# A change to a kernel

A Trainium2 kernel in raw Bass. Each change is traced through the code before it is run; then its result is given, and at the end why.

## The inputs

From the reference program:

~~~python
D_MODEL = 1024
BATCH = 1
SEQ = 512
DEPTH = 1
CHUNK = 64
SGU_BLOCK = 128
D_A = 1024
A_GROUPS = 8
A_GROUP_DIM = D_A // A_GROUPS
D_B = 1024
POOL_WINDOWS = (2, 4, 8, 16)
B_GROUPS = len(POOL_WINDOWS)
B_GROUP_DIM = D_B // B_GROUPS
D_C = 1024
CONV_WIDTH = 3
N_BRANCH = 3
SPLIT_SIZES = (D_A, D_A, D_A, D_B, D_B, D_C, D_C, D_C, D_C, N_BRANCH * D_MODEL)
N_IN = sum(SPLIT_SIZES)
SPLIT_OFFSETS = tuple(int(o) for o in np.cumsum(SPLIT_SIZES)[:-1])
RMS_EPS = 1e-6
LN_EPS = 1e-5
DEPTH_2 = 2
N_EVEN = (DEPTH_2 + 1) // 2
N_ODD = DEPTH_2 // 2
EPS = 1e-6
W_A = 1024
S5_GROUP = 16
S5_GROUPS = W_A // S5_GROUP
S5_STATE = 64
S5_DT_MIN = 1e-3
S5_DT_MAX = 1e-1
W_B = 1024
CONV_K = 31
EV_INNER = W_A + W_B
EV_IN = 2 * W_A + 3 * W_B
GLA_HEADS = 4
GLA_DV = 2048
GLA_DK = GLA_DV // 2
GLA_HK = GLA_DK // GLA_HEADS
GLA_HV = GLA_DV // GLA_HEADS
GLA_LOWRANK = 16
GLA_TAU = 16.0
GLA_CHUNK = 64
OD_IN = 2 * GLA_DK + 2 * GLA_DV + GLA_LOWRANK
_drawn_inputs = setup_inputs
def setup_inputs(seed=0):
    out = dict(first_inputs(seed))
    for name, value in second_inputs(seed + 1).items():
        if name != "x":
            out[name + "_2"] = value
    return out
def setup_inputs(seed=0):
    import zlib
    import numpy as np
    out = dict(_drawn_inputs(seed))
    spreads = {}
    factors = {'sgu_ln_g': 4.017,
     'sgu_ln_b': 8.0,
     'sgu_b': 3.22,
     'pool_b': 8.0,
     'conv_b': 8.0,
     's5_lambda_re_2': 200.0,
     's5_b_glu_2': 8.0,
     'conv_ln_b_2': 3.204,
     's5_lambda_im_2': 28.376,
     's5_log_dt_2': 30.528,
     's5_b_re_2': 38.88,
     's5_b_im_2': 39.656,
     's5_c_re_2': 39.024,
     's5_c_im_2': 38.84}
    for name, (base, spread) in spreads.items():
        noise = np.random.default_rng([zlib.crc32(name.encode()), seed]).standard_normal(out[name].shape)
        drawn = base * np.exp(spread * noise) if base else spread * noise
        out[name] = __import__('jax').numpy.asarray(drawn.astype(out[name].dtype))
    for name, factor in factors.items():
        out[name] = (out[name] * factor).astype(out[name].dtype)
    return out
~~~

## The kernel

This version passes the check below. Parts that the changes do not touch are left out, as marked.

~~~python
from contextlib import ExitStack
import numpy as np
import concourse.bass as bass
from concourse import mybir
F32 = mybir.dt.float32
F32R = mybir.dt.float32r
U32 = mybir.dt.uint32
ALU = mybir.AluOpType
ACT = mybir.ActivationFunctionType
P = 128
SEQ = 512
D = 1024
KT = D // P
TT = SEQ // P
NC = 512
RING = 4
# ... lines 17 to 24 left out
S5_GROUP = 16
S5_STATE = 64
SEG, SEG_CH = 8, 16
T4 = 4
NCH = SEQ // T4
FB = 8
PAIRS = D // (2 * S5_GROUP)
HEADS = 4
HK = 256
HV = 512
LOWRANK = 16
# ... lines 36 to 47 left out
JOBS = []
def _add(name, chunks=0, side=0, a=0, d=0, lo=None):
    JOBS.append((name, chunks, side, a, d, lo))
# ... lines 51 to 60 left out
for _i in range(4):
    _add(f"w_t.{_i}", side=1, a=2, d=2)
# ... lines 63 to 69 stand in the diff
_section("w_a", d=4)
_section("b_z", a=4)
for _i in range(2):
# ... lines 73 to 87 left out
for _u in range(2):
    _add(f"s5_t.{_u}", side=1, a=4)
for _i in range(4):
# ... lines 91 to 95 left out
for _i in range(2):
    _add(f"s5_y.{_i}", side=1, a=4)
for _i in range(2):
# ... lines 99 to 112 left out
def chunks_before(name):
    return _sum(1, NAMES.index(name))
def used_after(name):
    return _sum(1, NAMES.index(name) + 1)
def side_after(name, k=0):
    i = NAMES.index(name)
    return _sum(2, i) + (k if k else JOBS[i][2])
def act_after(name, k=0):
    i = NAMES.index(name)
    return _sum(3, i) + (k if k else JOBS[i][3])
def dve_after(name, k=0):
    i = NAMES.index(name)
    return _sum(4, i) + (k if k else JOBS[i][4])
UNITS = [j[0] for j in JOBS if j[1]]
N_STATIC = _sum(1, len(JOBS))
# ... lines 128 to 136 left out
    before = 16 * (N_STATIC // RING) + 32
# ... lines 138 to 143 left out
        self.eng, self.sem, self.n, self.base = eng, sem, 0, 0
    def inc(self, instruction):
        instruction.then_inc(self.sem, 1)
        self.n += 1
        return self.n
    def wait(self, n=None):
        self.eng.wait_ge(self.sem, self.base + (self.n if n is None else n))
def three_branch_s5_gla_kernel(nc, a, out):
    ctx = ExitStack()
    with ctx:
        def sem(name):
            return ctx.enter_context(nc.semaphore(name))
# ... lines 156 to 167 left out
        def put(name, where, shape, dt=F32, skip=0):
            return nc.alloc_sbuf_tensor_at(name, [P, *shape], dt, offset=at[where] + skip, align_bytes=4)
        WR = put("WR", "WR", [RING, 2, NC])
        WH = put("WH", "WH", [RING, 2, NC], F32R)
        WL = put("WL", "WL", [RING, 2, NC], F32R)
        HH = put("HH", "HH", [KT, SEQ], F32R)
        HL = put("HL", "HL", [KT, SEQ], F32R)
        YH = put("YH", "YH", [KT, SEQ], F32R)
        YL = put("YL", "YL", [KT, SEQ], F32R)
# ... lines 177 to 179 left out
        XN0 = put("XN0", "R1", [TT, D])
        V = put("V", "R1", [TT, D])
        CH = put("CH", "R1", [KT, PPAD + SEQ])
        U = put("U", "R2", [KT, SEQ])
        X = put("X", "R3", [TT, D])
        WIN = put("WIN", "R3", [3, PPAD + SEQ])
        M = put("M", "R4", [KT, SEQ])
        XN1 = put("XN1", "R4", [TT, D])
# ... lines 188 to 194 left out
        PR = put("PR", "R6", [3, P])
        GRE = put("GRE", "YH", [PAIRS, 5, S5_GROUP])
# ... lines 197 to 202 stand in the diff
        PT = put("PT", "R3", [2, PAIRS, S5_GROUP])
# ... lines 204 to 208 left out
        MJ = put("MJ", "SMALL", [4], skip=192)
# ... lines 210 to 212 left out
        STAT = put("STAT", "SMALL", [4, 4], skip=272)
        BNA = put("BNA", "SMALL", [4, 2], skip=336)
        EPS = put("EPS", "SMALL", [2], skip=368)
# ... lines 216 to 222 left out
        X1 = put("X1", "R3", [TT, D])
# ... lines 224 to 226 left out
        XN2 = put("XN2", "R5", [TT, D])
# ... lines 228 to 233 left out
        TAB = put("TAB", "R6", [2, PAIRS, SEG_CH])
        LAM64 = put("LAM64", "R6", [3, PAIRS], skip=4096)
        Q0 = put("Q0", "R6", [2, PAIRS, SEG_CH // 2], skip=4608)
# ... lines 237 to 243 stand in the diff
        YO2 = put("YO2", "R2", [TT, D])
# ... lines 245 to 247 left out
        LWR = put("LWR", "R4", [KT, LOWRANK], skip=8192)
        LWH = put("LWH", "R4", [KT, P], F32R)
        LWL = put("LWL", "R4", [KT, P], F32R, skip=4096)
        QD = put("QD", "R4", [2, SEQ])
        KE = put("KE", "R4", [2, SEQ], skip=4096)
# ... lines 253 to 271 left out
        def bank(name, m):
            return PS[:, 4 * (NAMES.index(name) % 2) + m, :]
# ... lines 274 to 277 left out
        w_loaded = [sem(f"w_loaded{i}") for i in range(RING)]
        w_hi, w_lo, weights_used = sem("w_hi"), sem("w_lo"), sem("weights_used")
        banks_act, banks_dve, side_done = sem("banks_act"), sem("banks_dve"), sem("side_done")
        act_seq, dve_seq, pool_seq = sem("act_seq"), sem("dve_seq"), sem("pool_seq")
        h_hi, h_lo, y_hi, y_lo = sem("h_hi"), sem("h_lo"), sem("y_hi"), sem("y_lo")
        x_in, prm_in, lam_in, c_in, b_in, sg_in, ln_in, d_in, bs_in = (sem(n) for n in (
            "x_in_unused", "prm_in", "lam_in", "c_in", "b_in", "sg_in", "ln_in", "d_in", "bs_in"))
        pw_in, x_again, frow_in, wt_in, vt_in, t6_in, x1_out, x1_in, prow0_in = (sem(n) for n in (
# ... lines 286 to 292 stand in the diff
        m_acc, sq_used, ke_done = sem("m_acc"), sem("sq_used"), sem("ke_done")
        lam_exp, lam_ang, lam_sin, lam_den, lam_rec = (sem(n) for n in (
# ... lines 295 to 298 left out
        tmp_free = sem("tmp_free")
        ya_ready, d_ready, yb_ready, pads = sem("ya_ready"), sem("d_ready"), sem("yb_ready"), sem("pads")
        cpads = sem("cpads")
        x1_done, xn1, sq1, std1, sq2, std2 = (sem(n) for n in (
            "x1_done", "xn1", "sq1", "std1", "sq2", "std2"))
        states, conv_done = sem("states"), sem("conv_done")
        carried, states_fixed = sem("carried"), sem("states_fixed")
        ya_final, z_cent, z_sq, z_norm, z_act, ones_in = (sem(n) for n in (
            "ya_final", "z_cent", "z_sq", "z_norm", "z_act", "ones_in"))
        sq3, std3, x2_done, sq4, std4, xn2 = (sem(n) for n in ("sq3", "std3", "x2_done", "sq4", "std4", "xn2"))
        lw_in, lw_zero, lw_hi, lw_lo, gla_consts = (sem(n) for n in (
            "lw_in", "lw_zero", "lw_hi", "lw_lo", "gla_consts"))
# ... lines 311 to 317 left out
        g_read, ats_copied, on_done, y2_add = (sem(n) for n in (
            "g_read", "ats_copied", "on_done", "y2_add"))
        o_sq, o_std, o_f, o_hi, o_lo, rr_in, st_done = (sem(n) for n in (
            "o_sq", "o_std", "o_f", "o_hi", "o_lo", "rr_in", "st_done"))
        sq5, std5, fin, fin_out, prow1_in = sem("sq5"), sem("std5"), sem("fin"), sem("fin_out"), sem("prow1_in")
        def col(name, kt, n=1):
            c = 8 * VEC[name] + kt
            return PRM[:, c:c + n]
        def tokens(dram):
            return dram.rearrange("(t p) d -> p t d", p=P)
        def correction(b, ri, q, slot):
            seg = S[:, :, FB * b:FB * b + FB, :].rearrange("p r g (s j) -> p r g s j", j=SEG_CH)
            shape = [P, FB, SEG - 1, SEG_CH - 1]
            return (FIX[:, slot], seg[:, ri, :, 1:SEG, 0:SEG_CH - 1],
                    TAB[:, q, FB * b:FB * b + FB, 0:SEG_CH - 1].unsqueeze(2).to_broadcast(shape),
                    seg[:, ri ^ q, :, 0:SEG - 1, SEG_CH - 1:SEG_CH].to_broadcast(shape),
                    ALU.subtract if (ri, q) == (0, 1) else ALU.add)
# ... lines 335 to 338 left out
        def _(sp):
# ... lines 340 to 368 left out
            def unit(name, src, col0):
                for q in range(4):
                    chunk(chunks_before(name) + q, src[q * 2 * P:(q + 1) * 2 * P, col0:col0 + NC])
            def section(name, src, col0, rows=D):
                n0 = chunks_before(name + ".0")
                per = rows // (2 * P)
                if n0 < RING:
                    for u in range(2):
                        if u:
                            c_tables()
                        for q in range(per):
                            chunk(n0 + u * per + q, src[q * 2 * P:(q + 1) * 2 * P, col0 + u * NC:col0 + (u + 1) * NC])
                    return
                with sp.Fori(0, 2) as u:
                    for q in range(per):
                        slot = q % RING
                        sp.wait_ge(w_lo, u * per + (n0 + q - RING + 1))
                        sp.dma_start(WR[:, slot, :, :],
                                     src[q * 2 * P:(q + 1) * 2 * P, bass.ds(u * NC + col0, NC)]
                                     .rearrange("(k p) n -> p k n", p=P)).then_inc(w_loaded[slot], 16)
# ... lines 389 to 402 left out
            sp.wait_ge(banks_act, act_after("w_t.3"))
            sp.wait_ge(banks_dve, dve_after("w_t.3"))
# ... lines 405 to 411 stand in the diff
            sp.dma_start(PW[:, :, :, :], a["pool_w"][0].rearrange("g (k p) d -> p g k d", p=P)).then_inc(pw_in, 16)
# ... lines 413 to 446 left out
            vt_in_half(0)
            t6_in_half(0)
            section("a_z2", ev_in, EV_IN["a_z2"])
            section("b_z2", ev_in, EV_IN["b_z2"])
            sp.wait_ge(states_fixed, 2)
            t6_in_half(1)
            sp.wait_ge(weights_used, used_after("b_z2.1"))
            vt_in_half(1)
            section("glu", a["s5_w_glu_2"][0], 0)
            ev_out = a["ev_w_out_2"][0]
# ... lines 457 to 466 stand in the diff
                for c0, width, src in pieces:
                    sp.dma_start(WR[:, j % RING, :, c0:c0 + width],
                                 src.rearrange("(k p) n -> p k n", p=P)).then_inc(w_loaded[j % RING], 16)
            def in_rows(q, col, width):
                return od_in[q * 2 * P:(q + 1) * 2 * P, bass.ds(col, width)]
            def qk_in(n, h):
                for q in range(4):
                    head_chunk(n, q, [(0, HK, in_rows(q, h * HK, HK)), (HK, HK, in_rows(q, h * HK + HEADS * HK, HK))])
            def gu_rows(h):
# ... lines 476 to 482 stand in the diff
                for q in range(4):
# ... lines 484 to 495 left out
                head(h, False)
# ... lines 497 to 505 stand in the diff
            pool.memset(TMP[:, :, :], 0.0).then_inc(zeroed, 1)
# ... lines 507 to 671 left out
            for g in range(1, SEG):
# ... lines 673 to 680 left out
                    seq.inc(o)
# ... lines 682 to 698 stand in the diff
# ... lines 699 to 706 left out
            pool.memset(YO2[:, :, :], 0.0).then_inc(y2_add, 8)
# ... lines 708 to 737 stand in the diff
                    act.activation(HH[:, kt0 + m, :], bank(job, m), ACT.Copy, scale=col(vec, kt0 + m)).then_inc(h_hi, 1)
            def evac(job, outs, func, waits=None, inc=banks_act, **kw):
                act.wait_ge(weights_used if job in UNITS else side_done,
# ... lines 741 to 754 left out
            def y_halves(ready, count, src, kts):
                for kt in kts:
# ... lines 757 to 770 stand in the diff
            act.dma_start(SGB[:, :, :].rearrange("p g i -> p (g i)"),
                          a["sgu_b"].rearrange("o g i -> o (g i)").broadcast_to([P, D])).then_inc(bs_in, 16)
# ... lines 773 to 812 left out
# ... lines 813 to 822 stand in the diff
            evac("b_p.1", [CH[:, 4 + m, PPAD:] for m in range(4)], ACT.Copy)
# ... lines 824 to 859 left out
# ... lines 860 to 877 stand in the diff
            evac("b_val.0", [CP[:, m, CPAD:] for m in range(4)], ACT.Copy)
# ... lines 879 to 903 left out
            act.wait_ge(tmp_free, 24)
            evac("a_z2.0", [AZ[:, m, :] for m in range(4)], ACT.Silu)
# ... lines 906 to 914 stand in the diff
                act.wait_ge(side_done, side_after(f"s5_y.{i}"))
# ... lines 916 to 952 left out
            for u in range(2):
                if u:
                    split()
                for m in range(4):
                    kt = 4 * u + m
                    act.wait_ge(banks_dve, dve_after(f"pw.{u}", m + 1))
# ... lines 959 to 971 stand in the diff
# ... lines 972 to 1033 left out
                    hsplit(n, out_at(last) + 2, 2, loaded(h, out_at(last)))
# ... lines 1035 to 1060 stand in the diff
            def turned(job, kt0, vec, version):
# ... lines 1062 to 1070 left out
            def h_low(version, src, kts):
                for kt in kts:
                    dve.wait_ge(h_hi, 8 * version + kt + 1)
                    dve.tensor_tensor(HL[:, kt, :], src(kt), HH[:, kt, :].bitcast(F32), ALU.subtract).then_inc(h_lo, 1)
            def times_tmp(dsts, src=TMP):
                for i, (job, m, d) in enumerate(dsts):
# ... lines 1077 to 1090 stand in the diff
            split()
# ... lines 1092 to 1118 left out
            for i in range(4):
                done(f"w_t.{i}")
                for ri in range(2):
                    dve.tensor_copy(WTS[64:P, ri, 8 * i:8 * i + 8, :],
                                    bank(f"w_t.{i}", 2 * ri + 1)[64:P, :].rearrange("p (r n) -> p r n", r=8)).then_inc(banks_dve, 1)
# ... lines 1124 to 1144 stand in the diff
                done(f"sgu.{i}")
# ... lines 1146 to 1211 left out
            def merge(job, u, version=None):
                done(job)
                for m in range(4):
                    kt = 4 * u + m
# ... lines 1216 to 1221 stand in the diff
            merge("w_b.0", 0)
# ... lines 1223 to 1253 left out
            for u in range(2):
                dve.wait_ge(banks_dve, dve_after(f"c_b.{u}"))
                times_tmp([(f"c_z.{u}", m, U[:, 4 * u + m, :]) for m in range(4)])
                y_low(2, lambda kt: U[:, kt, :], range(4 * u, 4 * u + 4))
# ... lines 1258 to 1286 stand in the diff
            times_tmp([("b_gate.0", m, CP[:, m, CPAD:]) for m in range(4)], GATEV)
# ... lines 1288 to 1293 left out
            todo = list(taps())
            conv = {"i": 0}
            def convolve(n):
                for kt, k, s in todo[conv["i"]:conv["i"] + n]:
                    w = PRM[:, 8 * (VEC_CONV + k) + kt:8 * (VEC_CONV + k) + kt + 1]
                    if k == 0:
                        if kt >= 2:
                            dve.wait_ge(conv_done, kt - 1)
                        conv[s] = seq.inc(dve.tensor_scalar(TMP[:, s, :], CP[:, kt, 0:SEQ], w, col("conv_b_2", kt), ALU.mult, ALU.add))
                    else:
                        seq.wait(conv[s])
                        last = k == CONV_K - 1
                        o = dve.scalar_tensor_tensor(CP[:, kt, CPAD:] if last else TMP[:, s, :], CP[:, kt, k:k + SEQ], w,
                                                     TMP[:, s, :], ALU.mult, ALU.add)
                        if last:
                            o.then_inc(conv_done, 1)
                        else:
                            conv[s] = seq.inc(o)
# ... lines 1312 to 1346 stand in the diff
                    dve.wait_ge(y_hi, 24 + kt + 1)
                    src = bank(f"y_t.{i}", m).rearrange("p (t c) -> p t c", t=T4)
                    seq.inc(dve.tensor_copy(YA[:, kt, :].rearrange("p (c t) -> p t c", t=T4), src))
                    dve.tensor_tensor(YL[:, kt, :].rearrange("p (c t) -> p t c", t=T4), src,
                                      YH[:, kt, :].bitcast(F32).rearrange("p (c t) -> p t c", t=T4), ALU.subtract).then_inc(y_lo, 1)
# ... lines 1352 to 1358 stand in the diff
                    h_low(3, lambda kt: YA[:, kt, :], range(4))
# ... lines 1360 to 1383 left out
            for u in range(2):
# ... lines 1385 to 1389 left out
                for m in range(4):
                    kt = 4 * u + m
                    dve.scalar_tensor_tensor(BZ[:, kt, :], bank(f"pw.{u}", m), col("b_pw", kt), BZ[:, kt, :],
# ... lines 1393 to 1419 stand in the diff
            dve.tensor_tensor(LWL[:, :, 0:LOWRANK], LWR[:, :, :], LWH[:, :, 0:LOWRANK].bitcast(F32), ALU.subtract).then_inc(lw_lo, 1)
# ... lines 1421 to 1524 left out
            with dve.Fori(0, HEADS - 1) as h:
# ... lines 1526 to 1538 stand in the diff
            state = {"n": 0}
            def free(name, skip=True):
# ... lines 1541 to 1546 left out
                if _sum(4, i - 1):
                    pe.wait_ge(banks_dve, _sum(4, i - 1))
# ... lines 1549 to 1555 stand in the diff
                    for kk in range(2):
                        kt = 2 * q + kk
                        kt_ready(kt)
                        for m in range(4):
                            if bank_ready and kt == 0:
                                bank_ready(m)
                            for i, (wi, ai) in enumerate(halves):
                                w, x = (WH, WL)[wi], acts(kt)[ai]
                                if rows:
                                    st, mv = tok(x, m), w[:, s, kk, :]
                                else:
                                    st, mv = w[:, s, kk, m * P:(m + 1) * P], x
                                mm = pe.matmul(out_banks[m], st, mv, start=(kt == 0 and i == 0), stop=(kt == 2 * per - 1 and i == 2))
                    mm.then_inc(weights_used, 1)
# ... lines 1570 to 1573 left out
            def acts_of(hi, lo):
                return lambda kt: (hi[:, kt, :], lo[:, kt, :])
# ... lines 1576 to 1587 stand in the diff
                r(7)
                n0 = chunks_before(names[0] + ".0")
# ... lines 1590 to 1690 left out
            section("g2", H, ready(h_lo, 0))
# ... lines 1692 to 1698 stand in the diff
            section("b_gate", H, ready(h_lo, 2), units=(0,))
# ... lines 1700 to 1747 left out
            for kt in range(KT):
                pe.wait_ge(z_sq, kt + 1)
                mm = pe.matmul(bank("var", 0), ONES[:, :], SQ[:, kt, :], start=(kt == 0), stop=(kt == KT - 1))
# ... lines 1751 to 1757 stand in the diff
            pe.wait_ge(lw_lo, 1)
            pe.wait_ge(h_lo, 48)
# ... lines 1760 to 1853 left out
~~~

## The check

Each version is built for the chip and then run in the instruction-level simulator with its race detector on. The run must end, and the outputs must be finite and agree with the reference within bounds. A version can fail by a data race, a semaphore race, a deadlock, NaN or inf, wrong values, a read of memory that it has not written, or a refusal by the build. The simulator fills memory that was never written with NaN and refuses most reads of bytes that still belong to an earlier tile. The race detector takes semaphore waits and drains, with what follows from them, as order. Queue order serves between TensorE's matmuls and transposes, except in the row-tile case below; on another engine it does not order a compute instruction's write after an earlier compute instruction's read, whatever the distance. It also counts as data races, when nothing orders them, two engines on one PSUM bank and 32-partition quadrant, reads included; two matmuls from different row tiles of one tiling mode into one bank and quadrant; and two Pool instructions in which different Q7 cores both read or both write the same 16 partitions, the cores being counted from each operand's start partition. A wait on an engine's compute instruction covers its earlier compute instructions. Most reads of SBUF or PSUM bytes last written under another tensor's name are refused, padding included.

## Change 1, to the kernel above

~~~diff
--- before.py
+++ after.py
@@ -63,7 +63,7 @@
 _add("sgu_t", side=1, a=2)
 _section("g0", a=4)
 for _i in range(2):
-    _add(f"k.{_i}", side=1, d=4)
+    _add(f"k.{_i}", side=1, a=4)
 for _i in range(2):
     _add(f"sgu.{_i}", side=1, d=4)
 _section("b_p", a=4)
@@ -197,6 +197,7 @@
         GNI = put("GNI", "YH", [PAIRS, 5, S5_GROUP], skip=10240)
         TM = put("TM", "YH", [PAIRS, 64], skip=20480)
         CRAW = put("CRAW", "YH", [2, 4, P], skip=28672)
+        KS = put("KS", "YH", [PAIRS // 2, T4, S5_GROUP], skip=28672)
         WST = put("WST", "R4", [2, PAIRS, T4, S5_GROUP])
         BRAW = put("BRAW", "R5", [2, PAIRS, S5_GROUP], skip=12288)
         WTS = put("WTS", "R3", [2, PAIRS, 64])
@@ -237,7 +238,7 @@
         SEG1 = put("SEG1", "R5", [2, PAIRS, SEG])
         SEG2 = put("SEG2", "R5", [2, PAIRS, SEG], skip=2048)
         FIX = put("FIX", "R5", [2, FB, SEG - 1, SEG_CH - 1])
-        PROW0 = put("PROW0", "R6", [D], skip=4096)
+        PROW0 = put("PROW0", "YL", [D])
         S = put("S", "YH", [2, PAIRS, NCH])
         YT = put("YT", "HH", [T4, D])
         YO = put("YO", "R2", [TT, D])
@@ -286,7 +287,7 @@
             "pw_in", "x_again", "frow_in", "wt_in", "vt_in", "t6_in", "x1_out", "x1_in", "prow0_in"))
         s5_out, zeros_out = sem("s5_out"), sem("zeros_out")
         x_in = [sem(f"x_in{t}") for t in range(TT)]
-        zeroed = sem("zeroed")
+        zeroed, lagged, tiles_done = sem("zeroed"), sem("lagged"), sem("tiles_done")
         consts = sem("consts")
         sq0, std0, xn0 = sem("sq0"), sem("std0"), sem("xn0")
         v_std, v_done = sem("v_std"), sem("v_done")
@@ -405,7 +406,7 @@
             for ri in range(2):
                 halves_out(d_wt[:, ri], lambda h: WTS[h, ri, :, :], s5_out)
             section("b_p", w_in, W_IN["b_p"])
-            sp.wait_ge(banks_dve, dve_after("k.1"))
+            sp.wait_ge(lagged, 2)
             halves_out(d_tm, lambda h: TM[h, :, :], s5_out)
             sp.wait_ge(side_done, side_after("sgu.1"))
             sp.wait_ge(ya_ready, 8)
@@ -457,10 +458,12 @@
             section("ev_a", ev_out[0:D, :], 0)
             sp.wait_ge(sq_used, KT)
             sp.dma_start(X1[:, :, :], tokens(d_x1)).then_inc(x1_in, 16)
-            sp.wait_ge(tmp_free, 32)
-            sp.dma_start(PROW0[:, :], a["norm_post_2"][0:1, :].broadcast_to([P, D])).then_inc(prow0_in, 16)
+            sp.wait_ge(ya_final, 8)
+            sp.dma_start(LWR[:, :, :], a["od_w_in_2"][0][:, 6 * D:6 * D + LOWRANK].rearrange("(k p) n -> p k n", p=P)).then_inc(lw_in, 16)
             section("pw", a["conv_w_pw_2"][0], 0)
             section("ev_b", ev_out[D:2 * D, :], 0)
+            sp.wait_ge(weights_used, used_after("pw.1"))
+            sp.dma_start(PROW0[:, :], a["norm_post_2"][0:1, :].broadcast_to([P, D])).then_inc(prow0_in, 16)
             od_in, od_out = a["od_w_in_2"][0], a["od_w_out_2"][0]
             def head_chunk(n, j, pieces):
                 sp.wait_ge(w_lo, n + (j - RING + 1))
@@ -476,7 +479,6 @@
                 sp.dma_start(GU[0:LOWRANK, :], a["gla_w_gate_up_2"][0][:, bass.ds(h * HK, HK)]).then_inc(gu_in, 16)
                 sp.dma_start(GU[LOWRANK:LOWRANK + 1, :], a["gla_b_gate_2"][0:1, bass.ds(h * HK, HK)]).then_inc(gu_in, 16)
             qk_in(N_STATIC, 0)
-            sp.wait_ge(x2_done, 4)
             gu_rows(0)
             def head(h, last):
                 n = head_base(h)
@@ -497,9 +499,10 @@
             head(HEADS - 1, True)
             sp.wait_ge(ot_out, 4 * HEADS)
             sp.dma_start(PROW1[:, :], a["norm_post_2"][1:2, :].broadcast_to([P, D])).then_inc(prow1_in, 16)
-            sp.wait_ge(fin, 4)
-            sp.dma_start(tokens(out[0]), YO2[:, :, :]).then_inc(fin_out, 16)
-            sp.wait_ge(fin_out, 16)
+            for t in range(TT):
+                sp.wait_ge(fin, t + 1)
+                sp.dma_start(tokens(out[0])[:, t, :], YO2[:, t, :]).then_inc(fin_out, 16)
+            sp.wait_ge(fin_out, 16 * TT)
         @block.gpsimd
         def _(pool):
             seq = Order(pool, pool_seq)
@@ -682,17 +685,19 @@
                 else:
                     o.then_inc(carried, 1)
             pool.wait_ge(carried, 1)
-            for b in range(PAIRS // FB):
+            for b in range(PAIRS // FB - 1):
                 for q in range(2):
                     fix, into, by, end, op = correction(b, 0, q, 0)
                     tt(fix, by, end, ALU.mult)
                     seq.wait()
                     o = pool.tensor_tensor(into, into, fix, op)
-                    if q == 0 or b < PAIRS // FB - 1:
+                    if q == 0 or b < PAIRS // FB - 2:
                         seq.inc(o)
                     else:
                         o.then_inc(states_fixed, 1)
-            pool.wait_ge(x2_done, 4)
+            pool.wait_ge(sq_used, KT)
+            pool.wait_ge(z_norm, KT)
+            pool.wait_ge(tmp_free, 32)
             seq.inc(pool.memset(CMASK[:, :], 1.0))
             seq.inc(pool.memset(ATS[:, :, :], 0.0))
             seq.inc(pool.memset(SMASK[:, :], 1.0))
@@ -708,30 +713,24 @@
         @block.scalar
         def _(act):
             seq = Order(act, act_seq)
-            state = {"unit": 0, "hi": 0, "y": 0}
+            state = {"chunk": 0, "hi": 0}
             lam = LS
             act.dma_start(lam[:, 0, :], a["s5_lambda_re_2"][0].rearrange("(r g) n -> (g n) r", g=2)).then_inc(lam_in, 16)
             act.dma_start(lam[:, 1, :], a["s5_lambda_im_2"][0].rearrange("(r g) n -> (g n) r", g=2)).then_inc(lam_in, 16)
             for g in range(2):
                 act.dma_start(lam[64 * g:64 * g + 64, 2, :],
                               a["s5_log_dt_2"].rearrange("o (r g) -> g o r", g=2)[g].broadcast_to([64, PAIRS])).then_inc(lam_in, 16)
-            def split(units=1):
-                for _u in range(units):
-                    if state["unit"] >= len(UNITS):
-                        return
-                    name = UNITS[state["unit"]]
-                    for n in range(chunks_before(name), used_after(name)):
-                        act.wait_ge(w_loaded[n % RING], 16 * (n // RING + 1))
-                        if n >= RING:
-                            act.wait_ge(weights_used, n - RING + 1)
-                        act.activation(WH[:, n % RING, :, :], WR[:, n % RING, :, :], ACT.Copy).then_inc(w_hi, 1)
-                    state["unit"] += 1
-            def rms(src, n, junk, waits, sq, std):
-                for t in range(n):
-                    waits(t)
-                    act.activation(junk(t), src(t), ACT.Square, accum_out=STAT[:, 0, t:t + 1]).then_inc(sq, 1)
-                act.wait_ge(sq, n)
-                act.activation(STAT[:, 1, 0:n], STAT[:, 0, 0:n], ACT.Sqrt, scale=1.0 / D, bias=EPS[:, 0:1]).then_inc(std, 1)
+            def split(count=4):
+                for n in range(state["chunk"], min(state["chunk"] + count, N_STATIC)):
+                    act.wait_ge(w_loaded[n % RING], 16 * (n // RING + 1))
+                    if n >= RING:
+                        act.wait_ge(weights_used, n - RING + 1)
+                    act.activation(WH[:, n % RING, :, :], WR[:, n % RING, :, :], ACT.Copy).then_inc(w_hi, 1)
+                state["chunk"] = min(state["chunk"] + count, N_STATIC)
+            def rms_tile(x, t, junk, sq, std):
+                act.activation(junk, x, ACT.Square, accum_out=STAT[:, 0, t:t + 1]).then_inc(sq, 1)
+                act.wait_ge(sq, t + 1)
+                act.activation(STAT[:, 1, t:t + 1], STAT[:, 0, t:t + 1], ACT.Sqrt, scale=1.0 / D, bias=EPS[:, 0:1]).then_inc(std, 1)
             def turned(job, kt0, vec, before=None):
                 for m in range(4):
                     act.wait_ge(side_done, side_after(job, m + 1))
@@ -757,14 +756,17 @@
                     act.wait_ge(ready, count(kt))
                     act.activation(YH[:, kt, :], src(kt), ACT.Copy).then_inc(y_hi, 1)
             act.wait_ge(consts, 2)
-            rms(lambda t: X[:, t, :], TT, lambda t: XN0[:, t, :], lambda t: act.wait_ge(x_in[t], 16), sq0, std0)
+            for t in range(TT):
+                act.wait_ge(x_in[t], 16)
+                rms_tile(X[:, t, :], t, XN0[:, t, :], sq0, std0)
             act.wait_ge(side_done, side_after("params"))
             for i, n in enumerate((116, 128, 120)):
                 act.activation(PRM[:, 128 * i:128 * i + n], bank("params", i)[:, 0:n], ACT.Copy).then_inc(banks_act, 1)
             act.wait_ge(banks_act, act_after("params"))
             turned("h_t.0", 0, "norm_g")
+            split(2)
             turned("h_t.1", 4, "norm_g")
-            split()
+            split(2)
             for i, name in enumerate(("sgu_ln_g", "sgu_ln_b")):
                 act.dma_start(LNROWS[:, i, :], a[name].broadcast_to([P, D])).then_inc(ln_in, 16)
             act.dma_start(SGW[:, :, :], a["sgu_w"][0].rearrange("g i j -> i g j")).then_inc(sg_in, 16)
@@ -813,10 +815,17 @@
             evac("g0.0", [G[:, m, :] for m in range(4)], ACT.Sigmoid)
             split()
             evac("g0.1", [G[:, 4 + m, :] for m in range(4)], ACT.Sigmoid)
+            for i in range(2):
+                act.wait_ge(side_done, side_after(f"k.{i}"))
+                if i:
+                    act.wait_ge(lagged, 1)
+                for m in range(4):
+                    half, r0 = slice(64 * (m % 2), 64 * (m % 2) + 64), 8 * (m // 2)
+                    act.activation(KS[half, r0:r0 + 8, :, :], bank(f"k.{i}", m)[half, :].rearrange("p (r l q) -> p r l q", r=8, l=T4),
+                                   ACT.Copy).then_inc(banks_act, 1)
             act.wait_ge(s5_out, 16 * 10)
-            y_halves(ya_ready, lambda kt: kt + 1, lambda kt: U[:, kt, :], range(4))
-            split()
-            y_halves(ya_ready, lambda kt: kt + 1, lambda kt: U[:, kt, :], range(4, 8))
+            y_halves(ya_ready, lambda kt: kt + 1, lambda kt: U[:, kt, :], range(8))
+            split()
             act.wait_ge(pads, 1)
             evac("b_p.0", [CH[:, m, PPAD:] for m in range(4)], ACT.Copy)
             split()
@@ -860,18 +869,23 @@
             via_tmp("c_z.1", ACT.Silu)
             y_halves(tmp_free, lambda kt: 8 + kt + 1, lambda kt: U[:, kt, :], range(4, 8))
             split()
-            split()
             act.wait_ge(weights_used, used_after("c_z.1"))
-            for kt in range(KT):
-                act.wait_ge(m_acc, 8 + kt + 1)
-                act.activation(HH[:, kt, :], M[:, kt, :], ACT.Copy).then_inc(h_hi, 1)
-            split()
-            split()
+            for u in range(2):
+                for kt in range(4 * u, 4 * u + 4):
+                    act.wait_ge(m_acc, 8 + kt + 1)
+                    act.activation(HH[:, kt, :], M[:, kt, :], ACT.Copy).then_inc(h_hi, 1)
+                split()
             act.wait_ge(h_lo, 16)
-            rms(lambda t: X[:, t, :], TT, lambda t: XN1[:, t, :],
-                lambda t: act.wait_ge(banks_dve, dve_after("w_out.1", t + 1)), sq1, std1)
-            rms(lambda t: X[:, t, :], TT, lambda t: XN1[:, t, :], lambda t: act.wait_ge(x1_done, t + 1), sq2, std2)
+            for t in range(TT):
+                act.wait_ge(banks_dve, dve_after("w_out.1", t + 1))
+                rms_tile(X[:, t, :], t, XN1[:, t, :], sq1, std1)
+                if t == TT - 1:
+                    split(1)
+                act.wait_ge(x1_done, t + 1)
+                rms_tile(X[:, t, :], t, XN1[:, t, :], sq2, std2)
+            split(1)
             turned("u_t.0", 0, "norm_pre0")
+            split(2)
             turned("u_t.1", 4, "norm_pre0")
             split()
             act.wait_ge(cpads, 1)
@@ -906,9 +920,9 @@
             split()
             evac("a_z2.1", [AZ[:, 4 + m, :] for m in range(4)], ACT.Silu)
             split()
+            split()
             act.wait_ge(states_fixed, 2)
             evac("b_z2.0", [BZ[:, m, :] for m in range(4)], ACT.Silu)
-            split()
             act.wait_ge(side_done, side_after("s5_y.0"))
             evac("b_z2.1", [BZ[:, 4 + m, :] for m in range(4)], ACT.Silu)
             for i in range(2):
@@ -959,13 +973,13 @@
                     act.activation(HH[:, kt, :], BZ[:, kt, :], ACT.Copy).then_inc(h_hi, 1)
             split()
             act.wait_ge(h_lo, 40)
-            rms(lambda t: YO[:, t, :], TT, lambda t: XN2[:, t, :],
-                lambda t: act.wait_ge(banks_dve, dve_after("ev_b.1", t + 1)), sq3, std3)
-            rms(lambda t: X1[:, t, :], TT, lambda t: XN2[:, t, :], lambda t: act.wait_ge(x2_done, t + 1), sq4, std4)
+            for t in range(TT):
+                act.wait_ge(banks_dve, dve_after("ev_b.1", t + 1))
+                rms_tile(YO[:, t, :], t, XN2[:, t, :], sq3, std3)
+                act.wait_ge(x2_done, t + 1)
+                rms_tile(X1[:, t, :], t, XN2[:, t, :], sq4, std4)
             turned("u2_t.0", 0, "norm_pre1")
             turned("u2_t.1", 4, "norm_pre1")
-            act.wait_ge(h_lo, 32)
-            act.dma_start(LWR[:, :, :], a["od_w_in_2"][0][:, 6 * D:6 * D + LOWRANK].rearrange("(k p) n -> p k n", p=P)).then_inc(lw_in, 16)
             act.wait_ge(lw_in, 16)
             act.wait_ge(lw_zero, 2)
             act.activation(LWH[:, :, 0:LOWRANK], LWR[:, :, :], ACT.Copy).then_inc(lw_hi, 1)
@@ -1035,26 +1049,31 @@
             with act.Fori(0, HEADS - 1) as h:
                 head(h, False)
             head(HEADS - 1, True)
-            act.wait_ge(y2_add, 8 * (HEADS + 1))
-            rms(lambda t: YO2[:, t, :], TT, lambda t: XN2[:, t, :], lambda t: None, sq5, std5)
+            for t in range(TT):
+                act.wait_ge(y2_add, 8 * HEADS + 4 + t + 1)
+                rms_tile(YO2[:, t, :], t, XN2[:, t, :], sq5, std5)
         @block.vector
         def _(dve):
             seq = Order(dve, dve_seq)
-            state = {"unit": 0, "via": 0}
-            def split(units=1):
-                for _u in range(units):
-                    if state["unit"] >= len(UNITS):
-                        return
-                    name = UNITS[state["unit"]]
-                    for n in range(chunks_before(name), used_after(name)):
-                        s = n % RING
-                        dve.wait_ge(w_hi, n + 1)
-                        dve.tensor_tensor(WL[:, s, :, :], WR[:, s, :, :], WH[:, s, :, :].bitcast(F32),
-                                          ALU.subtract).then_inc(w_lo, 1)
-                    state["unit"] += 1
+            state = {"chunk": 0, "via": 0}
+            def split(count=4):
+                for n in range(state["chunk"], min(state["chunk"] + count, N_STATIC)):
+                    s = n % RING
+                    dve.wait_ge(w_hi, n + 1)
+                    dve.tensor_tensor(WL[:, s, :, :], WR[:, s, :, :], WH[:, s, :, :].bitcast(F32),
+                                      ALU.subtract).then_inc(w_lo, 1)
+                state["chunk"] = min(state["chunk"] + count, N_STATIC)
             def done(job):
                 dve.wait_ge(weights_used if job in UNITS else side_done,
                             used_after(job) if job in UNITS else side_after(job))
+            def tile_done(job, t, n0):
+                if t < TT - 1:
+                    dve.wait_ge(tiles_done, n0 + t + 1)
+                else:
+                    dve.wait_ge(weights_used, used_after(job))
+            def rstd_tile(t):
+                seq.inc(dve.reciprocal(STAT[:, 3, t:t + 1], STAT[:, 1, t:t + 1]))
+                seq.wait()
             def rstd(k):
                 seq.inc(dve.reciprocal(STAT[:, 3, :], STAT[:, k, :]))
                 seq.wait()
@@ -1077,14 +1096,15 @@
                     dve.wait_ge(banks_act, act_after(job, m + 1))
                     dve.tensor_tensor(d, d, src[:, state["via"] % 2, :], ALU.mult).then_inc(tmp_free, 1)
                     state["via"] += 1
-            dve.wait_ge(std0, 1)
-            rstd(1)
             for t in range(TT):
+                dve.wait_ge(std0, t + 1)
+                rstd_tile(t)
                 dve.tensor_scalar(XN0[:, t, :], X[:, t, :], STAT[:, 3, t:t + 1], None, ALU.mult).then_inc(xn0, 1)
             dve.wait_ge(banks_act, act_after("params"))
             turned("h_t.0", 0, "norm_g", 0)
+            split(2)
             turned("h_t.1", 4, "norm_g", 0)
-            split()
+            split(2)
             dve.wait_ge(lam_den, 1)
             dve.reciprocal(LS[:, 18, :], LS[:, 17, :]).then_inc(lam_rec, 1)
             split()
@@ -1124,21 +1144,18 @@
             split()
             split()
             for i in range(2):
-                done(f"k.{i}")
-                for m in range(4):
-                    oc, g = 2 * i + m // 2, m % 2
-                    lags = bank(f"k.{i}", m)[64 * g:64 * g + 64, :].rearrange("p (r l q) -> p r l q", r=8, l=T4)
-                    tm = TM[64 * g:64 * g + 64, 8 * oc:8 * oc + 8, :].rearrange("p r (t q) -> p r t q", q=S5_GROUP)
-                    for lag in range(T4):
-                        if lag:
-                            seq.wait()
-                        for t in range(lag, T4):
-                            o = dve.scalar_tensor_tensor(tm[:, :, t, :], lags[:, :, lag, :], MJ[64 * g:64 * g + 64, t - lag:t - lag + 1],
-                                                         tm[:, :, t, :], ALU.mult, ALU.add)
-                            if lag == T4 - 1:
-                                o.then_inc(banks_dve, 1)
-                            else:
-                                seq.inc(o)
+                dve.wait_ge(banks_act, act_after(f"k.{i}"))
+                tm = TM[:, 16 * i:16 * i + 16, :].rearrange("p r (t q) -> p r t q", q=S5_GROUP)
+                for lag in range(T4):
+                    if lag:
+                        seq.wait()
+                    for t in range(lag, T4):
+                        o = dve.scalar_tensor_tensor(tm[:, :, t, :], KS[:, :, lag, :], MJ[:, t - lag:t - lag + 1],
+                                                     tm[:, :, t, :], ALU.mult, ALU.add)
+                        if lag == T4 - 1:
+                            o.then_inc(lagged, 1)
+                        else:
+                            seq.inc(o)
             dve.wait_ge(bs_in, 16)
             dve.wait_ge(tmp_free, 8)
             def sgu_out(i):
@@ -1216,6 +1233,10 @@
                     dve.tensor_tensor(TMP[:, m % 2, :], bank(job, m), G[:, kt, :], ALU.mult).then_inc(banks_dve, 1)
                     dve.wait_ge(banks_dve, dve_after(job, m + 1))
                     dve.tensor_tensor(M[:, kt, :], M[:, kt, :], TMP[:, m % 2, :], ALU.add).then_inc(m_acc, 1)
+                    if version and m:
+                        h_low(version, lambda kt: M[:, kt, :], [kt - 1])
+                if version:
+                    h_low(version, lambda kt: M[:, kt, :], [4 * u + 3])
             split()
             dve.wait_ge(banks_act, act_after("g1.1"))
             dve.wait_ge(banks_dve, dve_after("w_a.1"))
@@ -1258,29 +1279,29 @@
                 split()
             dve.wait_ge(banks_act, act_after("g2.1"))
             dve.wait_ge(m_acc, 8)
-            merge("w_c.0", 0)
-            split()
-            merge("w_c.1", 1)
-            h_low(1, lambda kt: M[:, kt, :], range(8))
+            merge("w_c.0", 0, 1)
+            split()
+            merge("w_c.1", 1, 1)
             split()
             dve.wait_ge(x_again, 16)
-            for u in range(2):
-                done(f"w_out.{u}")
-                for t in range(TT):
-                    dve.tensor_tensor(X[:, t, u * NC:(u + 1) * NC], bank(f"w_out.{u}", t), X[:, t, u * NC:(u + 1) * NC],
-                                      ALU.add).then_inc(banks_dve, 1)
-                if u == 0:
-                    split()
-            dve.wait_ge(std1, 1)
-            rstd(1)
+            done("w_out.0")
+            for t in range(TT):
+                dve.tensor_tensor(X[:, t, 0:NC], bank("w_out.0", t), X[:, t, 0:NC], ALU.add).then_inc(banks_dve, 1)
             dve.wait_ge(frow_in, 16)
             for t in range(TT):
+                tile_done("w_out.1", t, 0)
+                dve.tensor_tensor(X[:, t, NC:D], bank("w_out.1", t), X[:, t, NC:D], ALU.add).then_inc(banks_dve, 1)
+                dve.wait_ge(std1, t + 1)
+                rstd_tile(t)
                 dve.scalar_tensor_tensor(X[:, t, :], X[:, t, :], STAT[:, 3, t:t + 1], FROW[:, :], ALU.mult, ALU.mult).then_inc(x1_done, 1)
-            dve.wait_ge(std2, 1)
-            rstd(1)
-            for t in range(TT):
+                if t == TT - 1:
+                    split(1)
+                dve.wait_ge(std2, t + 1)
+                rstd_tile(t)
                 dve.tensor_scalar(XN1[:, t, :], X[:, t, :], STAT[:, 3, t:t + 1], None, ALU.mult).then_inc(xn1, 1)
+            split(1)
             turned("u_t.0", 0, "norm_pre0", 2)
+            split(2)
             turned("u_t.1", 4, "norm_pre0", 2)
             split()
             split()
@@ -1312,35 +1333,36 @@
                     conv["i"] += 1
             dve.wait_ge(tmp_free, 20)
             dve.wait_ge(m_acc, 16)
-            convolve(30)
-            split()
-            convolve(30)
-            split()
-            convolve(64)
-            split()
-            split()
+            def split_convolve(n):
+                for q in range(4):
+                    convolve(n // 4)
+                    split(1)
+            split_convolve(24)
+            split_convolve(24)
+            convolve(44)
+            split_convolve(20)
+            split_convolve(12)
             times_tmp([("b_gate.1", m, CP[:, 4 + m, CPAD:]) for m in range(4)], GATEV)
             dve.wait_ge(tmp_free, 24)
-            convolve(26)
-            split()
+            split_convolve(20)
+            split_convolve(24)
+            split_convolve(24)
+            dve.wait_ge(carried, 1)
+            steps = [(b, 1, q) for b in range(PAIRS // FB) for q in range(2)] + [(PAIRS // FB - 1, 0, q) for q in range(2)]
+            for k, (b, ri, q) in enumerate(steps):
+                if k >= 4 and k % 2 == 0 and k < 10:
+                    split(1)
+                fix, into, by, end, op = correction(b, ri, q, 1)
+                seq.wait()
+                seq.inc(dve.tensor_tensor(fix, by, end, ALU.mult))
+                seq.wait()
+                o = dve.tensor_tensor(into, into, fix, op)
+                if k < len(steps) - 1:
+                    seq.inc(o)
+                else:
+                    o.then_inc(states_fixed, 1)
+            split(1)
             convolve(30)
-            split()
-            dve.wait_ge(carried, 1)
-            for b in range(PAIRS // FB):
-                for q in range(2):
-                    fix, into, by, end, op = correction(b, 1, q, 1)
-                    seq.wait()
-                    seq.inc(dve.tensor_tensor(fix, by, end, ALU.mult))
-                    seq.wait()
-                    o = dve.tensor_tensor(into, into, fix, op)
-                    if q == 0 or b < PAIRS // FB - 1:
-                        seq.inc(o)
-                    else:
-                        o.then_inc(states_fixed, 1)
-            split()
-            convolve(30)
-            split()
-            convolve(len(todo))
             for i in range(2):
                 for m in range(4):
                     kt = 4 * i + m
@@ -1352,7 +1374,8 @@
             dve.wait_ge(side_done, side_after("s5_y.1"))
             dve.memset(ONES[:, :], 1.0 / D).then_inc(ones_in, 1)
             seq.wait()
-            split()
+            split_convolve(24)
+            convolve(len(todo))
             for u in range(2):
                 if u:
                     split()
@@ -1393,27 +1416,26 @@
                                              ALU.add, ALU.mult).then_inc(banks_dve, 1)
                 h_low(4, lambda kt: BZ[:, kt, :], range(4 * u, 4 * u + 4))
             split()
+            dve.wait_ge(ya_final, 8)
+            dve.memset(LWH[:, :, :].bitcast(F32), 0.0).then_inc(lw_zero, 1)
+            dve.memset(LWL[:, :, :].bitcast(F32), 0.0).then_inc(lw_zero, 1)
             dve.wait_ge(banks_act, act_after("ev_a.1"))
-            for u in range(2):
-                done(f"ev_b.{u}")
-                for t in range(TT):
-                    dve.tensor_tensor(YO[:, t, u * NC:(u + 1) * NC], bank(f"ev_b.{u}", t), YO[:, t, u * NC:(u + 1) * NC],
-                                      ALU.add).then_inc(banks_dve, 1)
-            dve.wait_ge(std3, 1)
-            rstd(1)
+            done("ev_b.0")
+            for t in range(TT):
+                dve.tensor_tensor(YO[:, t, 0:NC], bank("ev_b.0", t), YO[:, t, 0:NC], ALU.add).then_inc(banks_dve, 1)
             dve.wait_ge(prow0_in, 16)
             dve.wait_ge(x1_in, 16)
             for t in range(TT):
+                tile_done("ev_b.1", t, TT - 1)
+                dve.tensor_tensor(YO[:, t, NC:D], bank("ev_b.1", t), YO[:, t, NC:D], ALU.add).then_inc(banks_dve, 1)
+                dve.wait_ge(std3, t + 1)
+                rstd_tile(t)
                 seq.inc(dve.scalar_tensor_tensor(YO[:, t, :], YO[:, t, :], STAT[:, 3, t:t + 1], PROW0[:, :], ALU.mult, ALU.mult))
-            for t in range(TT):
-                seq.wait(seq.n - TT + 1 + t)
+                seq.wait()
                 dve.tensor_tensor(X1[:, t, :], X1[:, t, :], YO[:, t, :], ALU.add).then_inc(x2_done, 1)
-            dve.wait_ge(std4, 1)
-            rstd(1)
-            for t in range(TT):
+                dve.wait_ge(std4, t + 1)
+                rstd_tile(t)
                 dve.tensor_scalar(XN2[:, t, :], X1[:, t, :], STAT[:, 3, t:t + 1], None, ALU.mult).then_inc(xn2, 1)
-            dve.memset(LWH[:, :, :].bitcast(F32), 0.0).then_inc(lw_zero, 1)
-            dve.memset(LWL[:, :, :].bitcast(F32), 0.0).then_inc(lw_zero, 1)
             turned("u2_t.0", 0, "norm_pre1", 5)
             turned("u2_t.1", 4, "norm_pre1", 5)
             dve.wait_ge(lw_hi, 1)
@@ -1526,13 +1548,12 @@
                 head(h, False)
             head(HEADS - 1, True)
             seq.base, seq.n = 0, seq0 + HEADS * HSEQ_DVE
-            dve.wait_ge(std5, 1)
-            rstd(1)
             dve.wait_ge(prow1_in, 16)
             for t in range(TT):
+                dve.wait_ge(std5, t + 1)
+                rstd_tile(t)
                 seq.inc(dve.scalar_tensor_tensor(YO2[:, t, :], YO2[:, t, :], STAT[:, 3, t:t + 1], PROW1[:, :], ALU.mult, ALU.mult))
-            for t in range(TT):
-                seq.wait(seq.n - TT + 1 + t)
+                seq.wait()
                 dve.tensor_tensor(YO2[:, t, :], X1[:, t, :], YO2[:, t, :], ALU.add).then_inc(fin, 1)
         @block.tensor
         def _(pe):
@@ -1549,7 +1570,25 @@
                 if prev[5]:
                     pe.wait_ge(h_lo if prev[5][0] == "h" else y_lo, prev[5][1])
             halves = ((0, 0), (0, 1), (1, 0))
-            def unit(n0, out_banks, acts, kt_ready, rows, tok=None, slot0=0, per=4, chunks=None, bank_ready=None):
+            def unit(n0, out_banks, acts, kt_ready, rows, tok=None, slot0=0, per=4, chunks=None, bank_ready=None,
+                     by_tile=False):
+                if by_tile:
+                    for m in range(4):
+                        for q in range(4):
+                            if m == 0:
+                                pe.wait_ge(w_lo, n0 + (q + 1))
+                            for kk in range(2):
+                                kt = 2 * q + kk
+                                if m == 0:
+                                    kt_ready(kt)
+                                for i, (wi, ai) in enumerate(halves):
+                                    mm = pe.matmul(out_banks[m], tok(acts(kt)[ai], m), (WH, WL)[wi][:, q, kk, :],
+                                                   start=(kt == 0 and i == 0), stop=(kt == KT - 1 and i == 2))
+                            if m == 3:
+                                mm.then_inc(weights_used, 1)
+                            elif q == 3:
+                                mm.then_inc(tiles_done, 1)
+                    return
                 for q in chunks or range(per):
                     s = (slot0 + q) % RING
                     pe.wait_ge(w_lo, n0 + (q + 1))
@@ -1576,12 +1615,12 @@
             def ready(s, version):
                 return lambda kt: pe.wait_ge(s, 8 * version + min(kt, 7) + 1)
             H, Y = acts_of(HH, HL), acts_of(YH, YL)
-            def section(name, acts, r, rows=False, tok=tile, per=4, units=(0, 1)):
+            def section(name, acts, r, rows=False, tok=tile, per=4, units=(0, 1), by_tile=False):
                 for u in units:
                     job = f"{name}.{u}"
                     free(job)
                     unit(chunks_before(job), [bank(job, m) for m in range(4)], acts, r if u == 0 else (lambda kt: None),
-                         rows, tok, per=per)
+                         rows, tok, per=per, by_tile=by_tile and u == 1)
             def run(names, acts, r):
                 first = NAMES.index(names[0] + ".0")
                 need = [(_sum(3, first + i - 1), _sum(4, first + i - 1)) for i in range(2 * len(names))]
@@ -1692,7 +1731,7 @@
             section("c_b", H, ready(h_lo, 0))
             section("c_z", H, ready(h_lo, 0))
             section("w_c", Y, ready(y_lo, 2))
-            section("w_out", H, ready(h_lo, 1), rows=True)
+            section("w_out", H, ready(h_lo, 1), rows=True, by_tile=True)
             turn_tokens("u_t.0", XN1, 0, xn1)
             turn_tokens("u_t.1", XN1, 4, xn1)
             section("b_val", H, ready(h_lo, 2), units=(0,))
@@ -1751,7 +1790,7 @@
                 mm.then_inc(sq_used, 1)
             section("ev_a", H, ready(h_lo, 3), rows=True, units=(1,))
             section("pw", Y, ready(y_lo, 4))
-            section("ev_b", H, ready(h_lo, 4), rows=True)
+            section("ev_b", H, ready(h_lo, 4), rows=True, by_tile=True)
             turn_tokens("u2_t.0", XN2, 0, xn2)
             turn_tokens("u2_t.1", XN2, 4, xn2)
             free("lr")
~~~

### Trace

1. Hunks, in order.
 - JOBS: `k.0`, `k.1` go from `d=4` to `a=4`.
 - `KS` is placed at YH+28672; `PROW0` moves from R6+4096 to `YL`.
 - New semaphores `lagged`, `tiles_done`.
 - sp: TM store waits `lagged`; LWR load moves here from act; PROW0 load moves after `ev_b`; the `x2_done` wait before `gu_rows(0)` goes; output is stored per tile.
 - pool: three real-part correction blocks; `x2_done` 4 becomes `sq_used`, `z_norm`, `tmp_free` 32.
 - act: chunk-wise `split`, `rms_tile`, KS evacuation, moved splits.
 - dve: lag sums from KS, `h_low` inside `merge`, tile-wise residuals, regrouped convolution and corrections, earlier LWH/LWL memsets.
 - pe: `by_tile` for `w_out.1` and `ev_b.1`.

2. KS. It takes 16*4*16*4 = 4096 bytes, 28672 to 32768, the bytes of CRAW; TM ends at 20480+8192 = 28672. Act writes `KS[half, r0:r0+8]` from the matching bank half: m=0,1 give rows 0-7, m=2,3 rows 8-15. DVE row 16*i+8*(m//2) equals the old 8*oc. For lag 3 only t=3 runs, so `lagged` rises once per i: 1, 2. Does act overwrite KS too soon at i=1? `act.wait_ge(lagged, 1)` covers all DVE reads of i=0. Later YL writes follow `y_hi`, and act reaches them behind `s5_out` 160, behind the TM store gated by `lagged` 2. This closes, with the total of `s5_out` taken from unprinted stores.

3. Act now does all eight `y_halves` before the next split. If DVE splits that unit between `sgu_out(0)` and `sgu_out(1)`, act would wait `ya_ready` 8 while DVE waits `w_hi`. The DVE calls lie in lines 1146 to 1211, left out; nothing can be concluded.

4. `by_tile`. At m=0 PE waits all four `w_lo` values. Tiles 0, 1, 2 raise `tiles_done` at q=3; tile 3 raises `weights_used` four times. DVE waits 1, 2, 3 for `w_out.1`, then `weights_used`; for `ev_b.1`, n0=3 gives 4, 5, 6. PE writes bank t+1 while DVE reads bank t: different banks. The slot index `q` needs chunk counts divisible by four, which the unit lengths of four suggest.

5. Tile statistics at t=0. Act squares, waits sq1 1, takes the root; DVE waits std1 1, takes the reciprocal, waits on itself, scales X and raises `x1_done`. Act waits `x1_done` 1 before reusing STAT[0,0] and STAT[1,0]; DVE waits std2 1 before rewriting STAT[3,0]. At t=3 act's `split(1)` precedes its `x1_done` wait, and DVE's follows its `x1_done` increment. There is no cycle there, provided `w_out.1` was split earlier. The placement of that chunk after the last `w_out.1` tile fits `b_val.0`.

6. Split totals around the convolution. Old DVE: 4 units before `b_gate.1`, 4 after, 1 after ONES = 9. New: 1+1+1+1 = 4, then 3, then three chunks at k=4, 6, 8 and one after = 1, then 1: 9. Taps before `b_gate.1`: 24+24+44+20+12 = 124, as 30+30+64. Totals agree. Act gains a split before `states_fixed` and loses the one after it.

7. Corrections. Pool covers b=0,1,2 with ri=0 and increments at b=2, q=1. DVE covers ri=1 for b=0..3 and ri=0 for b=3, ten steps. Writes go to columns 0..14 of each segment and the cross reads use column 15, so neither engine reads what the other writes. FIX slots differ, and `seq.wait()` stands before each rewrite. `states_fixed` still reaches 2.

8. PROW0 in YL is loaded after `weights_used` reaches `used_after("pw.1")`, the last printed PE read of Y before it. DVE reads it after `prow0_in` 16, and the DMA writes all D columns. LWR and LWH/LWL sit in R4 and wait `ya_final` 8; the R4 tenant at that time is left out. GU's place is also left out.

9. Pool's wait. Before, `pool.wait_ge(x2_done, 4)` preceded every following memset, including `pool.memset(YO2[:, :, :], 0.0).then_inc(y2_add, 8)`. YO2 and YO are both `put(..., "R2", [TT, D])` with no skip: the same 16384 bytes. Now the printed waits are `sq_used` KT, `z_norm` KT and `tmp_free` 32. Do these imply that YO is finished? `sq_used` counts PE's variance matmuls, issued before `section("ev_a", ..., units=(1,))`. `z_norm` and `tmp_free` belong to the convolution branch and gating. None follows `ev_b`. YO is added into from `bank("ev_b.0", t)` and `bank("ev_b.1", t)`, squared by act, scaled with PROW0, and last read by the op that raises `x2_done`.

10. Is there another path holding Pool back? Pool's only printed neighbours are CMASK, ATS and SMASK memsets, which wait for nothing. The lines 699 to 706 are left out; in the earlier version no further wait was needed there, because `x2_done` had already passed. Semaphores on PE's variance work do not order Pool against DVE's later YO writes. So on the printed lines the YO2 memset overlaps DVE's read-modify-write and act's Square read of R2, with no order.

11. The remaining tail: final tile stores wait `fin` t+1 and sum to 64 = 16*TT. Act's first final tile waits `y2_add` 8*4+4+1 = 37, the last 40, the former total 8*5.

12. Weighing. Counts, banks, tile signals and corrections close. The fault that the printed lines show is the removed `x2_done` wait in front of the YO2 memset over live YO in R2; the detector would meet it before any wrong value in the output. A hang from the moved act split is possible but rests on unprinted lines. A hidden wait in lines 699 to 706 is the main way to a pass. The forecast is a data race.

Verdict before the run: it fails with a data race (chance of passing: 35 in 100).

### Result

The version deadlocked.

~~~text
DeadlockException: Deadlock detected!
simulate(): machine quiescent with 17 timeline(s) still parked — deadlock:
  core 0 I-10583: parked on SemWait { wait: SyncWait { sync_type: semaphore, id: 178, ant_name: Some("states_fixed"), wait_mode: sem_ge_imm, wait_value: Some(2), wait_reg: None }, receive_overhead_ns: 12 }
  core 0 I-1058: parked on SemWait { wait: SyncWait { sync_type: semaphore, id: 178, ant_name: Some("states_fixed"), wait_mode: sem_ge_imm, wait_value: Some(2), wait_reg: None }, receive_overhead_ns: 0 }
  core 0 I-1892: parked on SemWait { wait: SyncWait { sync_type: semaphore, id: 151, ant_name: Some("sq_used"), wait_mode: sem_ge_imm, wait_value: Some(8), wait_reg: None }, receive_overhead_ns: 8 }
  core 0 I-2814: parked on SemWait { wait: SyncWait { sync_type: semaphore, id: 100, ant_name: Some("w_loaded0"), wait_mode: sem_ge_imm, wait_value: Some(688), wait_reg: None }, receive_overhead_ns: 4 }
  core 0 I-4730: parked on SemWait { wait: SyncWait { sync_type: semaphore, id: 104, ant_name: Some("w_hi"), wait_mode: sem_ge_imm, wait_value: Some(169), wait_reg: None }, receive_overhead_ns: 7 }
[cut]
~~~

## Trying a fix

The cut message shows `w_hi` 169 and `w_loaded0` 688. Since 688 = 16*43, the latter is chunk 168, slot 0. Twelve `w_in` sections, `w_a`, `w_b`, `w_c`, `w_out` and five `ev_in` sections make 21*8 = 168, so chunk 168 likely opens `glu.0`. SP loads it only behind `sp.wait_ge(states_fixed, 2)`. Act's moved split waits for that load. DVE waits for Act's `w_hi` in the new `split(1)` at k=4, before step 9 raises the second `states_fixed`: a cycle. Formerly six units preceded the corrections and none stood among them. Now seven precede, and the eighth lies inside. Equal totals hid this. One repair is to raise `states_fixed` before DVE needs chunk 168. Moving only Act's split back leaves the cycle; loading `glu` earlier would reorder SP's transfers.

~~~diff
--- before.py
+++ after.py
@@ -1351,6 +1351,4 @@
             steps = [(b, 1, q) for b in range(PAIRS // FB) for q in range(2)] + [(PAIRS // FB - 1, 0, q) for q in range(2)]
             for k, (b, ri, q) in enumerate(steps):
-                if k >= 4 and k % 2 == 0 and k < 10:
-                    split(1)
                 fix, into, by, end, op = correction(b, ri, q, 1)
                 seq.wait()
@@ -1362,5 +1360,5 @@
                 else:
                     o.then_inc(states_fixed, 1)
-            split(1)
+            split()
             convolve(30)
             for i in range(2):
~~~

The ten corrections now need only `carried` and DVE's own counts, so `states_fixed` reaches 2, SP loads `glu.0`, Act converts it and DVE then splits all four chunks. The split total stays at nine units. Act's early split still delays `b_z2.0`; hidden waits in `vt_in_half(1)` could matter. The larger risk is the race of step 9: Pool's YO2 memset on R2 may lack order against YO, which the deadlock hid. Chance of passing: 50 in 100.

The patched version passed the check.

The pass confirms that DVE's splits before the last correction closed the cycle; the patched version was not run on a chip. This cures the fault: DVE raises `states_fixed` before it needs the chunk. It gives up the splits at k=4, 6 and 8 between corrections, while Act's early split stays. "Step 9" in the cause is loop index k=9, not the trace's step 9. The race that the forecast feared on YO2 was not reported. That chunk 168 opens `glu.0` is counted from the section sizes, since most of the job table is left out; the parked waits and the pass fit that count.

## Why change 1 failed

The rule that decides the case comes from the code: each engine's semaphore waits block what follows in its own queue, so an increment cannot depend on a load that waits for that increment. The old order protected these lines, because DVE's unit for `glu.0` came after its increment. A chip would hang too, since the Trainium skill's page on debugging hangs names unsatisfiable semaphore waits as a cause; not run.

The trace in hindsight. Step 6 counted rightly but stopped too early. It compared the totals (9 and 9) and noted that act "gains a split before `states_fixed`", but never asked which chunk that split and the one inside the corrections need, or when SP loads it. The printed SP lines put `sp.wait_ge(states_fixed, 2)` between `b_z2` and `glu`.

Step 7 ended with "`states_fixed` still reaches 2", which was false: it counted the increments but not the `split(1)` waits between the correction steps, and DVE never reached its own increment. Step 12 repeated this in "corrections close". The hang it left possible was that of step 3, around the `y_halves` and another act split; the cycle that occurred stands mostly in printed lines.

Steps 9 and 10 named a race on `YO2` because Pool lost its `x2_done` wait. The patched version keeps that edit and passed with the race detector on, so the finding was false under the check. Step 10 turned the unseen lines 699 to 706 into "no further wait was needed there", an assumption, and the forecast rested on it. What orders the memset is not printed.

To carry over. When a change moves a wait ahead of a semaphore increment in one queue, follow what the wait needs through the other engines and check that none of it waits for that increment. For weight-splitting, number the chunks on each engine and look at what the loading queue waits for before it loads them. Equal totals do not show this.
